# Start-up of the trunk kernel: input loads, norm scaling, transposes and one-off preparations interleaved with the first projection chunk

A Trainium2 kernel in raw Bass, reviewed for correctness before it was run.

## The reference

~~~python
import math
import jax, jax.numpy as jnp
from jax import lax
import numpy as np
D_MODEL = 2048
BATCH = 1
SEQ = 256
DEPTH = 1
CHUNK = 64
HEAD_DIM = 128
EPS = 1e-6
A_HEADS = D_MODEL // HEAD_DIM
A_LEFT_CHUNKS = 8
A_BAND = (A_LEFT_CHUNKS + 1) * CHUNK
A_MAX_REL = 128
A_WIDTH = A_HEADS * HEAD_DIM
B_HEADS = D_MODEL // (2 * HEAD_DIM)
B_QK_WIDTH = B_HEADS * 2 * HEAD_DIM
B_V_WIDTH = B_HEADS * 2 * HEAD_DIM
Q_BLOCK = 128
C_WIDTH = D_MODEL
C_GROUPS = 16
CONV_K = 3
N_BRANCH = 3
D_FF = 4 * D_MODEL
IN_COLS = 3 * A_WIDTH + 2 * B_QK_WIDTH + B_V_WIDTH + 3 * C_WIDTH
kernel_name = "chunk_causal_hybrid_gated_trunk"
def _rms(x, g):
    xf = x.astype(jnp.float32)
    y = xf * lax.rsqrt(jnp.mean(xf * xf, axis=-1, keepdims=True) + EPS)
    return (y * g.astype(jnp.float32)).astype(x.dtype)
def _chunked_relpos_attention(q, k, v, rel_bias):
    B, S, H, d = q.shape
    n_chunks = S // CHUNK
    pad = A_LEFT_CHUNKS * CHUNK
    kp = jnp.pad(k, ((0, 0), (pad, 0), (0, 0), (0, 0)))
    vp = jnp.pad(v, ((0, 0), (pad, 0), (0, 0), (0, 0)))
    qc = q.reshape(B, n_chunks, CHUNK, H, d)
    i_idx = jnp.arange(CHUNK)[:, None]
    j_idx = jnp.arange(A_BAND)
    rel = jnp.clip(i_idx + pad - j_idx[None, :], -A_MAX_REL, A_MAX_REL) + A_MAX_REL
    bias = rel_bias[:, rel].astype(jnp.float32)
    scale = d ** -0.5
    def one_chunk(c):
        q_c = lax.dynamic_index_in_dim(qc, c, axis=1, keepdims=False)
        k_b = lax.dynamic_slice_in_dim(kp, c * CHUNK, A_BAND, axis=1)
        v_b = lax.dynamic_slice_in_dim(vp, c * CHUNK, A_BAND, axis=1)
        s = jnp.einsum('bqhd,bkhd->bhqk', q_c, k_b,
                       preferred_element_type=jnp.float32) * scale + bias[None]
        valid = j_idx >= pad - c * CHUNK
        s = jnp.where(valid[None, None, None, :], s, -jnp.inf)
        p = jax.nn.softmax(s, axis=-1).astype(v.dtype)
        return jnp.einsum('bhqk,bkhd->bqhd', p, v_b)
    out = lax.map(one_chunk, jnp.arange(n_chunks))
    return out.transpose(1, 0, 2, 3, 4).reshape(B, S, H * d)
def _differential_attention(q1, q2, k1, k2, v, lam):
    B, S, H, d = q1.shape
    n_blocks = S // Q_BLOCK
    key_chunk = jnp.arange(S) // CHUNK
    scale = d ** -0.5
    q1b = q1.reshape(B, n_blocks, Q_BLOCK, H, d)
    q2b = q2.reshape(B, n_blocks, Q_BLOCK, H, d)
    def one_block(n):
        a1 = lax.dynamic_index_in_dim(q1b, n, axis=1, keepdims=False)
        a2 = lax.dynamic_index_in_dim(q2b, n, axis=1, keepdims=False)
        q_chunk = (n * Q_BLOCK + jnp.arange(Q_BLOCK)) // CHUNK
        mask = (key_chunk[None, :] <= q_chunk[:, None])[None, None]
        s1 = jnp.einsum('bqhd,bkhd->bhqk', a1, k1, preferred_element_type=jnp.float32) * scale
        s2 = jnp.einsum('bqhd,bkhd->bhqk', a2, k2, preferred_element_type=jnp.float32) * scale
        p1 = jax.nn.softmax(jnp.where(mask, s1, -jnp.inf), axis=-1)
        p2 = jax.nn.softmax(jnp.where(mask, s2, -jnp.inf), axis=-1)
        p = (p1 - lam * p2).astype(v.dtype)
        return jnp.einsum('bhqk,bkhe->bqhe', p, v)
    out = lax.map(one_block, jnp.arange(n_blocks))
    return out.transpose(1, 0, 2, 3, 4).reshape(B, S, H, 2 * d)
def _short_gated_conv(bg, cg, xin, conv_w):
    u = cg * xin
    y = lax.conv_general_dilated(u, conv_w[:, None, :].astype(u.dtype), window_strides=(1,),
                                 padding=[(CONV_K - 1, 0)],
                                 dimension_numbers=('NWC', 'WIO', 'NWC'),
                                 feature_group_count=C_WIDTH)
    return bg * y
def setup_inputs(seed: int = 0) -> dict:
    key = jax.random.key(seed)
    ks = jax.random.split(key, 24)
    f32 = jnp.float32
    def nrm(k, shape, scale):
        return jax.random.normal(k, shape, f32) * scale
    D = D_MODEL
    return {
        "x": nrm(ks[0], (BATCH, SEQ, D), 1.0),
        "norm1_g": 1.0 + nrm(ks[1], (DEPTH, D), 0.02),
        "w_in": nrm(ks[2], (DEPTH, D, IN_COLS), D ** -0.5),
        "w_gate": nrm(ks[3], (DEPTH, D, N_BRANCH * D), D ** -0.5),
        "b_gate": nrm(ks[4], (DEPTH, N_BRANCH * D), 0.01),
        "a_qn_g": 1.0 + nrm(ks[5], (DEPTH, HEAD_DIM), 0.02),
        "a_kn_g": 1.0 + nrm(ks[6], (DEPTH, HEAD_DIM), 0.02),
        "a_rel_bias": nrm(ks[7], (DEPTH, A_HEADS, 2 * A_MAX_REL + 1), 0.1),
        "b_qn_g": 1.0 + nrm(ks[8], (DEPTH, HEAD_DIM), 0.02),
        "b_kn_g": 1.0 + nrm(ks[9], (DEPTH, HEAD_DIM), 0.02),
        "b_lq1": nrm(ks[10], (DEPTH, HEAD_DIM), 0.1),
        "b_lk1": nrm(ks[11], (DEPTH, HEAD_DIM), 0.1),
        "b_lq2": nrm(ks[12], (DEPTH, HEAD_DIM), 0.1),
        "b_lk2": nrm(ks[13], (DEPTH, HEAD_DIM), 0.1),
        "b_subln_g": 1.0 + nrm(ks[14], (DEPTH, 2 * HEAD_DIM), 0.02),
        "c_conv_w": nrm(ks[15], (DEPTH, CONV_K, C_WIDTH), CONV_K ** -0.5),
        "w_o": nrm(ks[16], (DEPTH, D, D), D ** -0.5),
        "norm2_g": 1.0 + nrm(ks[17], (DEPTH, D), 0.02),
        "w_mlp1": nrm(ks[18], (DEPTH, D, D_FF), D ** -0.5),
        "w_mlp2": nrm(ks[19], (DEPTH, D_FF, D), D_FF ** -0.5),
    }
def reference(x, norm1_g, w_in, w_gate, b_gate, a_qn_g, a_kn_g, a_rel_bias,
              b_qn_g, b_kn_g, b_lq1, b_lk1, b_lq2, b_lk2, b_subln_g, c_conv_w,
              w_o, norm2_g, w_mlp1, w_mlp2):
    B, S, _ = x.shape
    sizes = [A_WIDTH, A_WIDTH, A_WIDTH, B_QK_WIDTH, B_QK_WIDTH, B_V_WIDTH,
             C_WIDTH, C_WIDTH, C_WIDTH]
    offsets = [int(o) for o in np.cumsum(sizes)[:-1]]
    for l in range(DEPTH):
        h = _rms(x, norm1_g[l])
        proj = h @ w_in[l]
        qa, ka, va, qb, kb, vb, bg, cg, xc = jnp.split(proj, offsets, axis=-1)
        qa = _rms(qa.reshape(B, S, A_HEADS, HEAD_DIM), a_qn_g[l])
        ka = _rms(ka.reshape(B, S, A_HEADS, HEAD_DIM), a_kn_g[l])
        va = va.reshape(B, S, A_HEADS, HEAD_DIM)
        out_a = _chunked_relpos_attention(qa, ka, va, a_rel_bias[l])
        qb = _rms(qb.reshape(B, S, B_HEADS, 2, HEAD_DIM), b_qn_g[l])
        kb = _rms(kb.reshape(B, S, B_HEADS, 2, HEAD_DIM), b_kn_g[l])
        vb = vb.reshape(B, S, B_HEADS, 2 * HEAD_DIM)
        lambda_init = 0.8 - 0.6 * math.exp(-0.3 * l)
        lam = (jnp.exp(jnp.sum(b_lq1[l].astype(jnp.float32) * b_lk1[l].astype(jnp.float32)))
               - jnp.exp(jnp.sum(b_lq2[l].astype(jnp.float32) * b_lk2[l].astype(jnp.float32)))
               + lambda_init)
        ob = _differential_attention(qb[..., 0, :], qb[..., 1, :], kb[..., 0, :], kb[..., 1, :], vb, lam)
        out_b = (_rms(ob, b_subln_g[l]) * (1.0 - lambda_init)).reshape(B, S, B_V_WIDTH)
        out_c = _short_gated_conv(bg, cg, xc, c_conv_w[l])
        gates = jax.nn.sigmoid(h @ w_gate[l] + b_gate[l])
        g_a, g_b, g_c = jnp.split(gates, N_BRANCH, axis=-1)
        x = x + (g_a * out_a + g_b * out_b + g_c * out_c) @ w_o[l]
        h2 = _rms(x, norm2_g[l])
        x = x + jnp.square(jax.nn.relu(h2 @ w_mlp1[l])) @ w_mlp2[l]
    return x
_drawn_inputs = setup_inputs
def setup_inputs(seed=0):
    import zlib
    import numpy as np
    out = dict(_drawn_inputs(seed))
    spreads = {}
    factors = {'b_gate': 8.0,
     'a_qn_g': 8.0,
     'a_kn_g': 8.0,
     'a_rel_bias': 8.0,
     'b_qn_g': 6.439,
     'b_kn_g': 6.013,
     'b_subln_g': 7.569,
     'norm2_g': 3.45}
    for name, (base, spread) in spreads.items():
        noise = np.random.default_rng([zlib.crc32(name.encode()), seed]).standard_normal(out[name].shape)
        drawn = base * np.exp(spread * noise) if base else spread * noise
        out[name] = __import__('jax').numpy.asarray(drawn.astype(out[name].dtype))
    for name, factor in factors.items():
        out[name] = (out[name] * factor).astype(out[name].dtype)
    return out
~~~

## The kernel before

This version passed the check below.

Parts that the change does not touch are left out, as marked.

~~~python
import math
from contextlib import ExitStack
import concourse.bass as bass
from concourse import mybir
def build_trunk(nc, x, norm1_g, w_in, w_gate, b_gate, a_qn_g, a_kn_g, a_rel_bias, b_qn_g, b_kn_g,
                b_lq1, b_lk1, b_lq2, b_lk2, b_subln_g, c_conv_w, w_o, norm2_g, w_mlp1, w_mlp2, out):
    F32, F32R = mybir.dt.float32, mybir.dt.float32r
    ALU, ACT, AX = mybir.AluOpType, mybir.ActivationFunctionType, mybir.AxisListType
    MUL, ADD, SUB = ALU.mult, ALU.add, ALU.subtract
    P = 128
    D = x.shape[2]
    NB = x.shape[1] // P
    T = NB * P
    N = 512
    KT = D // P
    STEPS = KT // 2
    HD = 128
    GROUPS = D // N
    NC = 12
    MAPS = N // HD
    KT4 = N // P
    CHUNK = 64
    MAX_REL = 128
    REL = a_rel_bias.shape[2]
    EXT = 384
    EPS = 1e-6
    SCALE = HD ** -0.5
    LAMBDA_INIT = 0.8 - 0.6 * math.exp(-0.3 * 0)
    NEG = -1.0e30
    RAW, RING = 4, 4
    AHEAD = RING - 1
    QUARTERS = w_mlp1.shape[2] // D
    WO0 = GROUPS * NC
    MLP0 = WO0 + GROUPS
    MC = 2 * GROUPS
    K_A, Q_A, V_A, G_A, K_B, Q_B, V_B, G_B, C_G, X_C, B_G, G_C = range(NC)
    PARTS = {K_A: (w_in, D), Q_A: (w_in, 0), V_A: (w_in, 2 * D), G_A: (w_gate, 0),
             K_B: (w_in, 4 * D), Q_B: (w_in, 3 * D), V_B: (w_in, 5 * D), G_B: (w_gate, D),
             C_G: (w_in, 7 * D), X_C: (w_in, 8 * D), B_G: (w_in, 6 * D), G_C: (w_gate, 2 * D)}
    def by_ktile(w):
        return w[0].rearrange("(k p) n -> p k n", p=P)
    ctx = ExitStack()
    with ctx:
        def sb(name, shape, dt=F32):
            return ctx.enter_context(nc.sbuf_tensor(name, shape, dt))
        def sem(name):
            return ctx.enter_context(nc.semaphore(name))
# ... lines 48 to 94 left out
        rel_ext = nc.dram_tensor("rel_ext", (D // HD, EXT), F32, kind="Internal")
        acc = [ctx.enter_context(nc.psum_tensor(f"acc{p}", [P, NB, N], F32)) for p in range(2)]
        side = [ctx.enter_context(nc.psum_tensor(f"side{p}", [P, 2 * N], F32)) for p in range(2)]
# ... lines 98 to 101 left out
        u1 = pbuf[:, 0:NB * N].rearrange("p (b n) -> p b n", b=NB)
        u2 = pbuf[:, NB * N:2 * NB * N].rearrange("p (b n) -> p b n", b=NB)
        scaled = [mix, gbuf]
        raw_full = [sem(f"raw_full{q}") for q in range(RAW)]
        hi_ready = sem("hi_ready")
        lo_ready = sem("lo_ready")
        step_done = sem("step_done")
        acc_read = [sem(f"acc_read{p}") for p in range(2)]
        side_full = [sem(f"side_full{p}") for p in range(2)]
        side_read = [sem(f"side_read{p}") for p in range(2)]
        act_hi = sem("act_hi")
        x_in = [sem(f"x_in{n}") for n in range(GROUPS)]
        gain1_in = sem("gain1_in")
        small_in = sem("small_in")
        rel_in = sem("rel_in")
        rel_rows_done = sem("rel_rows_done")
        rel_stored = sem("rel_stored")
        rel_loaded = sem("rel_loaded")
        rel_ready = sem("rel_ready")
        taps_in = sem("taps_in")
        gateb_in = sem("gateb_in")
        gain2_in = sem("gain2_in")
        ident_set = sem("ident_set")
        ident_ready = sem("ident_ready")
        mask_set = sem("mask_set")
# ... lines 127 to 173 left out
        SIDE = [["kT_a", "scores_a", "pT_a", "kT_b", "scores_b", "pT_b", "mixT"],
                ["qT_a", "scores_a", "pT_a", "out_a", "qT_b", "scores_b", "out_b"]]
        FIRST_SIDE = GROUPS // 2
# ... lines 177 to 179 left out
        HID_SIDE = H2_SIDE + GROUPS
        def acc_no(chunk_g, per, c):
            return chunk_g * (per // 2) + (c // 2 + 1)
        def read_no(chunk):
            return chunk // 2 + 1
        def ab(c):
            return 0 if c < K_B else 1
        block = ctx.enter_context(nc.Block())
        @block.sync
        def _(sp):
            def column(g, col=0):
                return g * N + col if isinstance(g, int) else (g + 1) * N + (col - N)
            def load_weights(w, chunk, n0):
                for q in range(RAW):
                    if not (isinstance(chunk, int) and chunk == 0):
                        sp.wait_ge(lo_ready, (chunk - 1) * STEPS + 2 * q + 2)
                    sp.dma_start(raw[:, q, :, :], by_ktile(w)[:, 4 * q:4 * q + 4, bass.ds(n0, N)]) \
                        .then_inc(raw_full[q], 16)
            def load_down(w, chunk, f, n):
                wk = w[0].rearrange("(k p) n -> p k n", p=P)
                for q in range(RAW):
                    sp.wait_ge(lo_ready, (chunk - 1) * STEPS + 2 * q + 2)
                    sp.dma_start(raw[:, q, :, :], wk[:, bass.ds(f * KT + 4 * q, 4), n * N:(n + 1) * N]) \
                        .then_inc(raw_full[q], 16)
            def load_group_constants(g):
                first = isinstance(g, int) and g == 0
                if first:
                    sp.wait_ge(rel_stored, 16)
                else:
                    sp.wait_ge(side_read[1], side_no(1, g - 1, "scores_a"))
                sp.dma_start(rel[:, :, :], bass.AP(rel_ext, g * (MAPS * EXT) + 1,
                                                   [[1, P], [EXT, MAPS], [1, 2 * P]])) \
                    .then_inc(rel_loaded, 16)
                if not first:
                    sp.wait_ge(conv_done, g + 1)
                taps = c_conv_w[0, :, bass.ds(column(g), N)]
                sp.dma_start(conv_w[:, :, :], taps.partition_broadcast(P)).then_inc(taps_in, 16)
                if not first:
                    sp.wait_ge(gate_done, g * 3)
                bias = b_gate[0, :].rearrange("(j n) -> j n", j=3)[:, bass.ds(column(g), N)]
                sp.dma_start(gate_b[:, :, :], bias.partition_broadcast(P)).then_inc(gateb_in, 16)
            def group_chunks(g, chunks):
                for c in chunks:
                    if c == 1:
                        load_group_constants(g)
                    w, col = PARTS[c]
                    load_weights(w, chunk_of(g, c), column(g, col))
            xr = x[0].rearrange("(b p) d -> p b d", p=P)
            sp.dma_start(resid[:, :, 0:N], xr[:, :, 0:N]).then_inc(x_in[0], 16)
            sp.dma_start(pbuf[:, :], norm1_g[0, :].partition_broadcast(P)).then_inc(gain1_in, 16)
            for n in range(1, GROUPS):
                sp.dma_start(resid[:, :, n * N:(n + 1) * N], xr[:, :, n * N:(n + 1) * N]) \
                    .then_inc(x_in[n], 16)
            group_chunks(0, [0])
            sp.wait_ge(rel_rows_done, 1)
            sp.dma_start(rel_ext.ap(), rel_rows[:, :]).then_inc(rel_stored, 16)
            group_chunks(0, [1])
            with sp.Fori(0, GROUPS - 1) as i:
                group_chunks(i, range(2, NC))
                group_chunks(i + 1, range(2))
            group_chunks(GROUPS - 1, range(2, NC))
            for n in range(GROUPS):
                load_weights(w_o, WO0 + n, n * N)
                if n == 0:
                    sp.wait_ge(conv_done, GROUPS + 1)
                    sp.dma_start(pbuf[:, :], norm2_g[0, :].partition_broadcast(P)).then_inc(gain2_in, 16)
            def quarter(f):
                for j in range(GROUPS):
# ... lines 248 to 253 left out
            for n in range(GROUPS):
                last = MLP0 + QUARTERS * MC - GROUPS + n
                sp.wait_ge(acc_read[last % 2], read_no(last))
                sp.dma_start(outr[:, :, n * N:(n + 1) * N], resid[:, :, n * N:(n + 1) * N]) \
                    .then_inc(stored, 16)
            sp.wait_ge(stored, 16 * GROUPS)
        @block.tensor
        def _(pe):
            def transpose_tile(pair, src):
# ... lines 263 to 266 left out
                return last
            def step(chunk, parity, s, act):
                pe.wait_ge(lo_ready, chunk * STEPS + (s + 1))
                for kk in range(2):
                    k = 2 * s + kk
# ... lines 272 to 279 left out
            def free_acc(g, per, c):
                pe.wait_ge(acc_read[c % 2], acc_no(g, per, c) - 1)
            def start_side(pair, no):
                pe.wait_ge(side_read[pair], no - 1)
            def transpose_keys(g, c):
                no = side_no(0, g, "kT_a" if c == K_A else "kT_b")
                start_side(0, no)
                pe.wait_ge(kn_done, g * 2 + (ab(c) + 1))
                for m in range(MAPS):
                    for b in range(NB):
# ... lines 290 to 292 left out
            def transpose_queries(g, c):
                no = side_no(1, g, "qT_a" if c == Q_A else "qT_b")
                start_side(1, no)
                pe.wait_ge(acc_read[c % 2], acc_no(g, NC, c))
                for m in range(MAPS):
                    for b in range(NB):
# ... lines 299 to 301 left out
            def scores(g, br):
                name = "scores_" + br
                pe.wait_ge(side_read[0], side_no(0, g, "kT_" + br))
                pe.wait_ge(side_read[1], side_no(1, g, "qT_" + br))
                for m in range(MAPS):
                    last = nc.tensor.matmul(side[0][:, m * T:(m + 1) * T], qT[:, m, P:T], kT[:, m, :],
# ... lines 308 to 313 left out
            def transpose_probs_a(g):
                start_side(1, side_no(1, g, "pT_a"))
                start_side(0, side_no(0, g, "pT_a"))
                pe.wait_ge(exp_done, g * 2 + 1)
                for t in list(range(8, 12)) + list(range(8)):
                    m, part = t // 3, t % 3
# ... lines 320 to 324 left out
            def transpose_probs_b(g):
                start_side(0, side_no(0, g, "pT_b"))
                pe.wait_ge(comb_done, g + 1)
                for t in range(6):
                    m, part = 2 * (t // 3), t % 3
# ... lines 330 to 332 left out
            def values(g, br, heads, width):
                start_side(1, side_no(1, g, "out_" + br))
                pe.wait_ge(side_read[0], side_no(0, g, "pT_" + br))
                c = V_A if br == "a" else V_B
                pe.wait_ge(acc_read[c % 2], acc_no(g, NC, c))
                for h in range(heads):
                    cols = slice(h * width, (h + 1) * width)
# ... lines 340 to 346 left out
            def transpose_mix(g):
                start_side(0, side_no(0, g, "mixT"))
                pe.wait_ge(mix_done, g + 1)
                transpose_tile(0, mix).then_inc(side_full[0], 1)
            def group_chunks(g, chunks):
                first = isinstance(g, int) and g == 0
                for c in chunks:
                    for s in range(STEPS):
# ... lines 355 to 366 left out
                        elif (c, s) == (4, 5):
                            values(g, "a", MAPS, HD)
                        elif (c, s) == (5, 5):
                            transpose_keys(g, K_B)
                        elif (c, s) == (6, 2):
                            transpose_queries(g, Q_B)
                        elif (c, s) == (7, 0):
                            scores(g, "b")
                        elif (c, s) == (8, 1):
                            transpose_probs_b(g)
                        elif (c, s) == (8, 4):
                            values(g, "b", MAPS // 2, 2 * HD)
                        if first and c == 0 and s % 2 == 0:
                            pe.wait_ge(side_read[s // 2 % 2], s // 4 + 1)
                        step(chunk_of(g, c), c % 2, s, act_in)
            pe.wait_ge(ident_ready, 1)
            for n in range(GROUPS):
                if n >= 2:
                    start_side(n % 2, n // 2 + 1)
                pe.wait_ge(x_scaled, n + 1)
                transpose_tile(n % 2, scaled[n % 2]).then_inc(side_full[n % 2], 1)
            group_chunks(0, range(2))
            with pe.Fori(0, GROUPS - 1) as i:
                group_chunks(i, range(2, NC))
                group_chunks(i + 1, range(2))
            group_chunks(GROUPS - 1, range(2, NC))
            def transpose_h2(n):
                start_side(0, H2_SIDE + n + 1)
                pe.wait_ge(x1_scaled, n + 1)
                transpose_tile(0, gbuf).then_inc(side_full[0], 1)
            for n in range(GROUPS):
                for s in range(STEPS):
                    if s == 0:
                        free_acc(0, 2, WO0 + n)
                        if n == 0:
                            pe.wait_ge(side_read[0], side_no(0, GROUPS - 2, "mixT"))
                    if (n, s) == (0, 5):
                        transpose_mix(GROUPS - 1)
                    if (n, s) == (0, 6):
                        pe.wait_ge(side_read[0], side_no(0, GROUPS - 1, "mixT"))
                    if n > 0 and s == 3:
                        transpose_h2(n - 1)
                    step(WO0 + n, n % 2, s, act_mid)
            def transpose_hidden(f, j):
                start_side(0, f * GROUPS + (HID_SIDE + j + 1))
                pe.wait_ge(acc_read[j % 2], f * (MC // 2) + read_no(MLP0 + j))
                transpose_tile(0, qbuf).then_inc(side_full[0], 1)
            def quarter_chunks(f, chunks):
                first = isinstance(f, int) and f == 0
                for j in chunks:
                    for s in range(STEPS):
                        if s == 0:
                            pe.wait_ge(acc_read[j % 2], f * (MC // 2) + (MLP0 + j) // 2)
                        if first and j == 0:
                            if s == 0:
                                pe.wait_ge(side_read[0], H2_SIDE + GROUPS - 1)
                            elif s == 3:
                                transpose_h2(GROUPS - 1)
                            elif s == 6:
                                pe.wait_ge(side_read[0], H2_SIDE + GROUPS)
                        if 1 <= j <= GROUPS and s == 2:
                            transpose_hidden(f, j - 1)
                        if j == GROUPS and s == 0:
                            pe.wait_ge(side_read[0], f * GROUPS + (HID_SIDE + GROUPS - 1))
                        if j == GROUPS and s == 6:
                            pe.wait_ge(side_read[0], f * GROUPS + (HID_SIDE + GROUPS))
                        step(f * MC + (MLP0 + j), j % 2, s, act_in if j < GROUPS else act_mid)
            quarter_chunks(0, [0])
# ... lines 435 to 439 left out
        def _(act):
            def round_weights(chunk, i, reuse=True):
                q, half = i % STEPS // 2, i % 2
                act.wait_ge(raw_full[q], (chunk + i // STEPS) * 16 + 16)
                if reuse:
                    act.wait_ge(step_done, chunk * STEPS + (i - RING + 1))
                nc.scalar.activation(w_hi[:, i % RING, :, :], raw[:, q, 2 * half:2 * half + 2, :],
                                     ACT.Copy).then_inc(hi_ready, 1)
            def result_of(chunk):
                act.wait_ge(step_done, chunk * STEPS + STEPS)
            def evacuate(g, c, dst):
                result_of(chunk_of(g, c))
# ... lines 452 to 454 left out
            def keys_out(g, br):
                act.wait_ge(side_full[0], side_no(0, g, "kT_" + br))
                i = "ab".index(br)
                nc.scalar.activation(kT[:, :, :], side[0][:, :].rearrange("p (m t) -> p m t", m=MAPS),
                                     ACT.Copy, scale=kq_gain[:, i:i + 1]).then_inc(side_read[0], 1)
            def queries_out(g, br):
                act.wait_ge(side_full[1], side_no(1, g, "qT_" + br))
                nc.scalar.activation(qT[:, :, :], side[1][:, :].rearrange("p (m t) -> p m t", m=MAPS),
                                     ACT.Copy).then_inc(side_read[1], 1)
            def exponentials(g, br, b):
                if b == 1:
# ... lines 466 to 476 left out
            def probs_out(g, br, tiles):
                act.wait_ge(side_full[0], side_no(0, g, "pT_" + br))
                nc.scalar.activation(pT[:, 0:tiles, :],
                                     side[0][:, 0:tiles * P].rearrange("p (t k) -> p t k", k=P),
                                     ACT.Copy).then_inc(side_read[0], 1)
            def square_sums_b(g):
                act.wait_ge(side_full[1], side_no(1, g, "out_b"))
# ... lines 484 to 493 left out
            def shift_u(g):
                act.wait_ge(acc_read[X_C % 2], acc_no(g, NC, X_C))
                act.wait_ge(zero_rows, g + 1)
                for d, dst in ((1, u1), (2, u2)):
                    act.dma_start(dst[d:P, :, :], kbuf[0:P - d, :, :]).then_inc(shifted, 16)
                    act.dma_start(dst[0:d, 1, :], kbuf[P - d:P, 0, :]).then_inc(shifted, 16)
            def split_high(pair, no, dst, n):
                act.wait_ge(side_full[pair], no)
                nc.scalar.activation(dst[:, 0, bass.ds(n * KT4, KT4), :],
                                     side[pair][:, :].rearrange("p (t k) -> p t k", t=KT4),
                                     ACT.Copy).then_inc(act_hi, 1)
            def group_chunks(g, chunks):
                first = isinstance(g, int) and g == 0
                for c in chunks:
                    for s in range(STEPS):
                        round_weights(chunk_of(g, c), s + AHEAD, reuse=not (first and c == 0 and s == 0))
                        if c == 0 and not first:
                            if s == 1:
                                gate(g - 1, G_C)
                            elif s == 5:
                                split_high(0, side_no(0, g - 1, "mixT"), act_mid, g - 1)
                        if (c, s) == (1, 0):
                            evacuate(g, K_A, kbuf)
                        elif (c, s) == (1, 6):
                            keys_out(g, "a")
                        elif (c, s) == (2, 0):
                            evacuate(g, Q_A, qbuf)
                        elif (c, s) == (2, 3):
                            queries_out(g, "a")
# ... lines 523 to 530 left out
                        elif (c, s) == (4, 2):
                            act.wait_ge(conv_done, g + 1)
                            probs_out(g, "a", 8)
                        elif (c, s) == (5, 0):
# ... lines 535 to 545 left out
                        elif (c, s) == (7, 5):
                            exponentials(g, "b", 0)
                        elif (c, s) == (8, 1):
                            gate(g, G_B)
                        elif (c, s) == (8, 2):
                            probs_out(g, "b", 6)
                        elif (c, s) == (8, 5):
                            square_sums_b(g)
                        elif (c, s) == (9, 0):
                            evacuate(g, C_G, kbuf)
                        elif (c, s) == (10, 1):
                            shift_u(g)
            for n in range(GROUPS):
                act.wait_ge(x_in[n], 16)
                if n > 0:
                    act.wait_ge(x_squared, n)
                for b in range(NB):
                    last = nc.scalar.activation(scratch2[:, b, :], resid[:, b, n * N:(n + 1) * N],
                                                ACT.Square, accum_out=ss_x[:, b, n:n + 1])
                last.then_inc(x_squared, 1)
                split_high(n % 2, n // 2 + 1, act_in, n)
            for i in range(AHEAD):
                round_weights(0, i, reuse=False)
            act.wait_ge(lam_sum, 1)
            nc.scalar.activation(lam_e[:, :], lam2[:, :], ACT.Exp).then_inc(lam_exp, 1)
            act.wait_ge(rx_done, 1)
            act.wait_ge(kq_gain_done, 2)
            group_chunks(0, range(2))
            with act.Fori(0, GROUPS - 1) as i:
                group_chunks(i, range(2, NC))
                group_chunks(i + 1, range(2))
            group_chunks(GROUPS - 1, range(2, NC))
            def x1_squares(n):
                act.wait_ge(acc_read[n % 2], read_no(WO0 + n))
                if n > 0:
                    act.wait_ge(x1_squared, n)
                for b in range(NB):
                    last = nc.scalar.activation(scratch2[:, b, :], resid[:, b, n * N:(n + 1) * N],
                                                ACT.Square, accum_out=ss_h[:, b, n:n + 1])
                last.then_inc(x1_squared, 1)
# ... lines 586 to 606 left out
            def hidden_high(f, j):
                act.wait_ge(hid_squared, f * GROUPS + (j + 1))
                nc.scalar.activation(act_mid[:, 0, j * KT4:(j + 1) * KT4, :],
                                     kbuf[:, :, :].rearrange("p b (t k) -> p (b t) k", k=T),
                                     ACT.Copy).then_inc(act_hi, 1)
            def quarter_chunks(f, chunks, last_quarter=False):
                first = isinstance(f, int) and f == 0
                for j in chunks:
# ... lines 615 to 635 left out
        def _(dve):
            def low_weights(chunk, i, reuse=True):
                q, half = i % STEPS // 2, i % 2
                dve.wait_ge(hi_ready, chunk * STEPS + (i + 1))
                if reuse:
                    dve.wait_ge(step_done, chunk * STEPS + (i - RING + 1))
                nc.vector.tensor_tensor(w_lo[:, i % RING, :, :], raw[:, q, 2 * half:2 * half + 2, :],
                                        w_hi[:, i % RING, :, :].bitcast(F32), SUB).then_inc(lo_ready, 1)
            def result_of(chunk):
                dve.wait_ge(step_done, chunk * STEPS + STEPS)
            def mean_squares(g, e):
                dve.wait_ge(sq_done, g * 4 + (e + 1))
                nc.vector.tensor_reduce(sumsq[:, :], scratch.rearrange("p (i d) -> p i d", d=HD),
                                        AX.X, ADD).then_inc(ss_done, 1)
                dve.wait_ge(ss_done, g * 4 + (e + 1))
                nc.vector.tensor_scalar(meansq[:, :], sumsq[:, :], 1.0 / HD, EPS, MUL, ADD) \
                    .then_inc(ms_done, 1)
            def biased_scores(g, br, b):
# ... lines 654 to 659 left out
                for m in range(MAPS):
# ... lines 661 to 666 left out
                    last = nc.vector.scalar_tensor_tensor(
                        out=o, in0=side[pair][:, m * width:(m + 1) * width], scalar=r_q[:, i:i + 1],
                        in1=add, op0=MUL, op1=ADD)
                last.then_inc(side_read[pair], 1)
            def row_max(g, br):
                dve.wait_ge(side_read[1], side_no(1, g, "scores_" + br))
                nc.vector.tensor_reduce(neg_max[:, MAPS:2 * MAPS], s3[:, :, 0:T], AX.X, ALU.max,
                                        negate=True)
# ... lines 675 to 680 left out
            def difference(g):
# ... lines 682 to 684 left out
                nc.vector.scalar_tensor_tensor(out=lam_ratio[:, :], in0=pairs[:, :, 0],
                                               scalar=neg_lam[:, 0:1], in1=rpairs[:, :, 1],
                                               op0=MUL, op1=MUL).then_inc(ratio_done, 1)
                dve.wait_ge(ratio_done, g + 1)
                for b in range(NB):
# ... lines 690 to 704 left out
            def probs_out_a(g):
                dve.wait_ge(side_full[1], side_no(1, g, "pT_a"))
                nc.vector.tensor_copy(pT[:, 8:12, :], side[1][:, 0:N].rearrange("p (t k) -> p t k", k=P)) \
                    .then_inc(side_read[1], 1)
            def out_a(g, b):
                if b == 0:
# ... lines 711 to 719 left out
                if b == 1:
                    last.then_inc(side_read[1], 1)
            def mean_squares_b(g):
                dve.wait_ge(ssb_done, g + 1)
                nc.vector.tensor_scalar(ms_b[:, :], ss_b[:, :], 1.0 / (2 * HD), EPS, MUL, ADD) \
                    .then_inc(msb_done, 1)
            def out_b(g):
                dve.wait_ge(rstdb_done, g + 1)
                first_sums = r_sum[:, :].rearrange("p (i two) -> p i two", two=2)[:, :, 0]
                nc.vector.tensor_tensor(coef_b[:, :], first_sums, r_b[:, :], MUL).then_inc(coefb_done, 1)
                dve.wait_ge(coefb_done, g + 1)
                for b in range(NB):
                    for h in range(2):
                        i = 2 * b + h
                        cols = slice(b * N + h * 2 * HD, b * N + (h + 1) * 2 * HD)
                        last = nc.vector.scalar_tensor_tensor(
                            out=scratch[:, cols], in0=side[1][:, cols], scalar=coef_b[:, i:i + 1],
                            in1=sub_g[:, h, :], op0=MUL, op1=MUL)
                last.then_inc(side_read[1], 1)
            def times(g, c, dst):
                result_of(chunk_of(g, c))
# ... lines 741 to 745 left out
            def add_c(g):
# ... lines 747 to 752 left out
                nc.vector.tensor_tensor(mix[:, :, :], mix[:, :, :], kbuf[:, :, :], ADD) \
                    .then_inc(mix_done, 1)
            def split_low(pair, no, hi_no, dst, n):
                dve.wait_ge(side_full[pair], no)
                dve.wait_ge(act_hi, hi_no)
                tiles = bass.ds(n * KT4, KT4)
                nc.vector.tensor_tensor(dst[:, 1, tiles, :],
                                        side[pair][:, :].rearrange("p (t k) -> p t k", t=KT4),
                                        dst[:, 0, tiles, :].bitcast(F32), SUB).then_inc(side_read[pair], 1)
            def group_chunks(g, chunks):
                first = isinstance(g, int) and g == 0
                for c in chunks:
                    for s in range(STEPS):
                        low_weights(chunk_of(g, c), s + AHEAD, reuse=not (first and c == 0 and s == 0))
                        if c == 0 and not first:
                            if s == 0:
                                dve.wait_ge(mixb_done, g)
                                gate_sum(g - 1, G_C, 2)
                            elif s == 3:
                                add_c(g - 1)
                            elif s == 6:
                                split_low(0, side_no(0, g - 1, "mixT"), g + GROUPS, act_mid, g - 1)
                        if (c, s) == (1, 2):
                            mean_squares(g, 0)
                        elif (c, s) == (2, 2):
                            mean_squares(g, 1)
                        elif (c, s) == (3, 1):
# ... lines 780 to 788 left out
                        elif (c, s) == (4, 2):
                            dve.wait_ge(conv_done, g + 1)
                            probs_out_a(g)
                        elif (c, s) == (4, 6):
# ... lines 793 to 808 left out
                        elif (c, s) == (8, 0):
                            gate_sum(g, G_B, 1)
                        elif (c, s) == (8, 6):
                            mean_squares_b(g)
                        elif (c, s) == (9, 0):
                            out_b(g)
                        elif (c, s) == (10, 0):
                            dve.wait_ge(acc_read[C_G % 2], acc_no(g, NC, C_G))
                            times(g, X_C, kbuf)
                        elif (c, s) == (11, 0):
                            dve.wait_ge(conv_done, g + 2)
                            times(g, B_G, kbuf)
            dve.wait_ge(gain1_in, 16)
            for n in range(GROUPS):
                dve.wait_ge(x_in[n], 16)
                if n >= 2:
                    dve.wait_ge(side_full[n % 2], n // 2)
                for b in range(NB):
                    last = nc.vector.tensor_tensor(scaled[n % 2][:, b, :], resid[:, b, n * N:(n + 1) * N],
                                                   pbuf[:, n * N:(n + 1) * N], MUL)
                last.then_inc(x_scaled, 1)
                if n >= 1:
                    split_low((n - 1) % 2, (n - 1) // 2 + 1, n, act_in, n - 1)
            split_low(1, 2, GROUPS, act_in, GROUPS - 1)
            dve.wait_ge(x_squared, GROUPS)
            nc.vector.tensor_reduce(ms_x[:, :], ss_x[:, :, :], AX.X, ADD).then_inc(ssx_done, 1)
            dve.wait_ge(ssx_done, 1)
            nc.vector.tensor_scalar(ms_x[:, :], ms_x[:, :], 1.0 / D, EPS, MUL, ADD).then_inc(msx_done, 1)
            for i in range(AHEAD):
                low_weights(0, i, reuse=False)
            dve.wait_ge(rel_in, 16)
            nc.vector.tensor_copy(rel_rows[:, REL:EXT],
                                  rel_rows[:, REL - 1:REL].to_broadcast([D // HD, EXT - REL])) \
                .then_inc(rel_rows_done, 1)
            dve.wait_ge(small_in, 16 * 10)
            for i in range(2):
                nc.vector.scalar_tensor_tensor(out=kq_gain[:, i:i + 1], in0=gains[:, 2 * i:2 * i + 1],
                                               scalar=SCALE, in1=gains[:, 2 * i + 1:2 * i + 2],
                                               op0=MUL, op1=MUL).then_inc(kq_gain_done, 1)
            dve.wait_ge(x_scaled, GROUPS)
            nc.vector.tensor_scalar(sub_g[:, :, :], sub_g[:, :, :], 1.0 - LAMBDA_INIT, None, MUL) \
                .then_inc(conv_done, 1)
            for i in range(2):
                nc.vector.tensor_tensor(lam_v[:, 2 * i, :], lam_v[:, 2 * i, :], lam_v[:, 2 * i + 1, :],
                                        MUL).then_inc(lam_prod, 1)
            dve.wait_ge(lam_prod, 2)
            nc.vector.tensor_reduce(lam2[:, :], lam_v[:, 0:4:2, :], AX.X, ADD).then_inc(lam_sum, 1)
            dve.wait_ge(lam_exp, 1)
            nc.vector.tensor_tensor(neg_lam[:, :], lam_e[:, 1:2], lam_e[:, 0:1], SUB).then_inc(lam_diff, 1)
            dve.wait_ge(lam_diff, 1)
            nc.vector.tensor_scalar(neg_lam[:, :], neg_lam[:, :], LAMBDA_INIT, None, SUB) \
                .then_inc(lam_done, 1)
            dve.wait_ge(lam_done, 1)
            dve.wait_ge(conv_done, 1)
            dve.wait_ge(rx_done, 1)
            dve.wait_ge(mask_ready, 1)
            group_chunks(0, range(2))
            with dve.Fori(0, GROUPS - 1) as i:
                group_chunks(i, range(2, NC))
                group_chunks(i + 1, range(2))
            group_chunks(GROUPS - 1, range(2, NC))
            def add_residual(chunk, parity, n):
                result_of(chunk)
                cols = slice(n * N, (n + 1) * N)
                nc.vector.tensor_tensor(resid[:, :, cols], acc[parity][:, :, :], resid[:, :, cols], ADD) \
                    .then_inc(acc_read[parity], 1)
            def scale_x1(n):
                dve.wait_ge(acc_read[n % 2], read_no(WO0 + n))
                if n > 0:
# ... lines 878 to 883 left out
            for n in range(GROUPS):
                for s in range(STEPS):
# ... lines 886 to 900 left out
                    elif s == 4:
                        split_low(0, H2_SIDE + n, HI0 + n, act_in, n - 1)
            def quarter_chunks(f, chunks, last_quarter=False):
                first = isinstance(f, int) and f == 0
                for j in chunks:
                    for s in range(STEPS):
# ... lines 907 to 924 left out
                        if 1 <= j <= GROUPS and s == 4:
                            dve.wait_ge(act_hi, f * GROUPS + (HI0 + GROUPS + j))
                            tiles = slice((j - 1) * KT4, j * KT4)
                            nc.vector.tensor_tensor(
                                act_mid[:, 1, tiles, :],
                                kbuf[:, :, :].rearrange("p b (t k) -> p (b t) k", k=T),
                                act_mid[:, 0, tiles, :].bitcast(F32), SUB).then_inc(side_read[0], 1)
                        if j > GROUPS and s == 0:
                            add_residual(f * MC + (MLP0 + j - 1), (j - 1) % 2, j - 1 - GROUPS)
# ... lines 934 to 940 left out
        def _(pool):
# ... lines 942 to 944 left out
            nc.gpsimd.affine_select(out=ident[:, :], in_=ident[:, :], compare_op=ALU.not_equal, fill=1.0,
                                    base=0, pattern=[[-1, P]], channel_multiplier=1) \
                .then_inc(ident_ready, 1)
            pool.wait_ge(mask_set, 1)
            nc.gpsimd.memset(mask[0:CHUNK, T - CHUNK:T], NEG).then_inc(mask_ready, 1)
            nc.gpsimd.memset(neg_half[:, :], -0.5).then_inc(half_ready, 1)
            pool.wait_ge(half_ready, 1)
            def rsqrt(dst, src, n):
                return nc.gpsimd.tensor_tensor(dst, src, neg_half[:, 0:n], ALU.pow)
            pool.dma_start(rel_rows[:, 0:REL], a_rel_bias[0]).then_inc(rel_in, 16)
            for i, v in enumerate((a_qn_g, a_kn_g, b_qn_g, b_kn_g)):
                pool.dma_start(gains[:, i:i + 1], v[0, :].rearrange("(d o) -> d o", o=1)) \
                    .then_inc(small_in, 16)
            for i, v in enumerate((b_lq1, b_lk1, b_lq2, b_lk2)):
                pool.dma_start(lam_v[:, i, :], v[0, :].partition_broadcast(P)).then_inc(small_in, 16)
            for i in range(2):
                pool.dma_start(sub_g[:, i, :], b_subln_g[0, :].partition_broadcast(P)) \
# ... lines 962 to 1020 left out
_INS = ["x", "norm1_g", "w_in", "w_gate", "b_gate", "a_qn_g", "a_kn_g", "a_rel_bias", "b_qn_g", "b_kn_g",
        "b_lq1", "b_lk1", "b_lq2", "b_lk2", "b_subln_g", "c_conv_w", "w_o", "norm2_g", "w_mlp1", "w_mlp2"]
def kernel(**inputs):
# ... lines 1024 to 1029 left out
    for name in _INS:
        a = _np.ascontiguousarray(inputs[name])
        arrays[f"in_{name}_dram"] = a
        args.append(nc.dram_tensor(f"in_{name}_dram", a.shape, _mybir.dt.from_np(a.dtype),
                                   kind="ExternalInput").ap())
    shape = arrays["in_x_dram"].shape
    args.append(nc.dram_tensor("out_dram", shape, _mybir.dt.float32, kind="ExternalOutput").ap())
# ... lines 1037 to 1040 left out
~~~

## The change

The old start-up loaded all of x and the whole norm gain, scaled, transposed and split all four column groups, and only then began the first projection chunk. The new one loads x, the gain and the first weight chunk slice by slice, and starts the chunk once group 0 is split into its high and low parts. Groups 1 to 3 are scaled, transposed, squared and split between steps of chunk 0 on the tensor, scalar and vector engines. The relative-bias extension, gains, mean square and lambda products also move into that chunk, to shorten the time before the first matmul.

~~~diff
--- before.py
+++ after.py
@@ -110,9 +110,8 @@
         side_full = [sem(f"side_full{p}") for p in range(2)]
         side_read = [sem(f"side_read{p}") for p in range(2)]
         act_hi = sem("act_hi")
         x_in = [sem(f"x_in{n}") for n in range(GROUPS)]
-        gain1_in = sem("gain1_in")
         small_in = sem("small_in")
         rel_in = sem("rel_in")
         rel_rows_done = sem("rel_rows_done")
         rel_stored = sem("rel_stored")
@@ -190,10 +189,9 @@
             def column(g, col=0):
                 return g * N + col if isinstance(g, int) else (g + 1) * N + (col - N)
             def load_weights(w, chunk, n0):
                 for q in range(RAW):
-                    if not (isinstance(chunk, int) and chunk == 0):
-                        sp.wait_ge(lo_ready, (chunk - 1) * STEPS + 2 * q + 2)
+                    sp.wait_ge(lo_ready, (chunk - 1) * STEPS + 2 * q + 2)
                     sp.dma_start(raw[:, q, :, :], by_ktile(w)[:, 4 * q:4 * q + 4, bass.ds(n0, N)]) \
                         .then_inc(raw_full[q], 16)
             def load_down(w, chunk, f, n):
                 wk = w[0].rearrange("(k p) n -> p k n", p=P)
@@ -224,14 +222,15 @@
                         load_group_constants(g)
                     w, col = PARTS[c]
                     load_weights(w, chunk_of(g, c), column(g, col))
             xr = x[0].rearrange("(b p) d -> p b d", p=P)
-            sp.dma_start(resid[:, :, 0:N], xr[:, :, 0:N]).then_inc(x_in[0], 16)
-            sp.dma_start(pbuf[:, :], norm1_g[0, :].partition_broadcast(P)).then_inc(gain1_in, 16)
-            for n in range(1, GROUPS):
-                sp.dma_start(resid[:, :, n * N:(n + 1) * N], xr[:, :, n * N:(n + 1) * N]) \
-                    .then_inc(x_in[n], 16)
-            group_chunks(0, [0])
+            w, col = PARTS[0]
+            for n in range(GROUPS):
+                cols = slice(n * N, (n + 1) * N)
+                sp.dma_start(resid[:, :, cols], xr[:, :, cols]).then_inc(x_in[n], 16)
+                sp.dma_start(pbuf[:, cols], norm1_g[0, cols].partition_broadcast(P)).then_inc(x_in[n], 16)
+                sp.dma_start(raw[:, n, :, :], by_ktile(w)[:, 4 * n:4 * n + 4, col:col + N]) \
+                    .then_inc(raw_full[n], 16)
             sp.wait_ge(rel_rows_done, 1)
             sp.dma_start(rel_ext.ap(), rel_rows[:, :]).then_inc(rel_stored, 16)
             group_chunks(0, [1])
             with sp.Fori(0, GROUPS - 1) as i:
@@ -375,17 +374,21 @@
                         elif (c, s) == (8, 1):
                             transpose_probs_b(g)
                         elif (c, s) == (8, 4):
                             values(g, "b", MAPS // 2, 2 * HD)
-                        if first and c == 0 and s % 2 == 0:
-                            pe.wait_ge(side_read[s // 2 % 2], s // 4 + 1)
+                        if first and c == 0:
+                            if s % 2 == 0:
+                                pe.wait_ge(side_read[s // 2 % 2], s // 4 + 1)
+                            if s in (1, 2, 4):
+                                transpose_x((s + 1) // 2 + s // 4)
                         step(chunk_of(g, c), c % 2, s, act_in)
-            pe.wait_ge(ident_ready, 1)
-            for n in range(GROUPS):
+            def transpose_x(n):
                 if n >= 2:
                     start_side(n % 2, n // 2 + 1)
                 pe.wait_ge(x_scaled, n + 1)
                 transpose_tile(n % 2, scaled[n % 2]).then_inc(side_full[n % 2], 1)
+            pe.wait_ge(ident_ready, 1)
+            transpose_x(0)
             group_chunks(0, range(2))
             with pe.Fori(0, GROUPS - 1) as i:
                 group_chunks(i, range(2, NC))
                 group_chunks(i + 1, range(2))
@@ -506,8 +509,20 @@
                 first = isinstance(g, int) and g == 0
                 for c in chunks:
                     for s in range(STEPS):
                         round_weights(chunk_of(g, c), s + AHEAD, reuse=not (first and c == 0 and s == 0))
+                        if c == 0 and first:
+                            if s == 1:
+                                split_high(1, 1, act_in, 1)
+                                x_squares(1)
+                            elif s == 2:
+                                split_high(0, 2, act_in, 2)
+                            elif s == 3:
+                                x_squares(2)
+                            elif s == 4:
+                                split_high(1, 2, act_in, 3)
+                            elif s == 5:
+                                x_squares(3)
                         if c == 0 and not first:
                             if s == 1:
                                 gate(g - 1, G_C)
                             elif s == 5:
@@ -554,24 +569,27 @@
                         elif (c, s) == (9, 0):
                             evacuate(g, C_G, kbuf)
                         elif (c, s) == (10, 1):
                             shift_u(g)
-            for n in range(GROUPS):
-                act.wait_ge(x_in[n], 16)
+            def x_squares(n):
+                act.wait_ge(x_in[n], 32)
                 if n > 0:
                     act.wait_ge(x_squared, n)
                 for b in range(NB):
                     last = nc.scalar.activation(scratch2[:, b, :], resid[:, b, n * N:(n + 1) * N],
                                                 ACT.Square, accum_out=ss_x[:, b, n:n + 1])
                 last.then_inc(x_squared, 1)
-                split_high(n % 2, n // 2 + 1, act_in, n)
-            for i in range(AHEAD):
-                round_weights(0, i, reuse=False)
+            round_weights(0, 0, reuse=False)
+            split_high(0, 1, act_in, 0)
+            round_weights(0, 1, reuse=False)
+            x_squares(0)
+            round_weights(0, 2, reuse=False)
+            group_chunks(0, [0])
             act.wait_ge(lam_sum, 1)
             nc.scalar.activation(lam_e[:, :], lam2[:, :], ACT.Exp).then_inc(lam_exp, 1)
             act.wait_ge(rx_done, 1)
             act.wait_ge(kq_gain_done, 2)
-            group_chunks(0, range(2))
+            group_chunks(0, [1])
             with act.Fori(0, GROUPS - 1) as i:
                 group_chunks(i, range(2, NC))
                 group_chunks(i + 1, range(2))
             group_chunks(GROUPS - 1, range(2, NC))
@@ -763,8 +781,29 @@
                 first = isinstance(g, int) and g == 0
                 for c in chunks:
                     for s in range(STEPS):
                         low_weights(chunk_of(g, c), s + AHEAD, reuse=not (first and c == 0 and s == 0))
+                        if c == 0 and first:
+                            if s == 0:
+                                scale_x(2)
+                            elif s == 1:
+                                split_low(1, 1, 2, act_in, 1)
+                            elif s == 2:
+                                scale_x(3)
+                                split_low(0, 2, 3, act_in, 2)
+                            elif s == 3:
+                                extend_rel_rows()
+                            elif s == 4:
+                                split_low(1, 2, 4, act_in, 3)
+                            elif s == 5:
+                                prepare_gains()
+                            elif s == 6:
+                                mean_squares_x()
+                            elif s == 7:
+                                lambda_products()
+                        if first and (c, s) == (1, 0):
+                            negative_lambda()
+                            dve.wait_ge(rx_done, 1)
                         if c == 0 and not first:
                             if s == 0:
                                 dve.wait_ge(mixb_done, g)
                                 gate_sum(g - 1, G_C, 2)
@@ -817,53 +856,58 @@
                             times(g, X_C, kbuf)
                         elif (c, s) == (11, 0):
                             dve.wait_ge(conv_done, g + 2)
                             times(g, B_G, kbuf)
-            dve.wait_ge(gain1_in, 16)
-            for n in range(GROUPS):
-                dve.wait_ge(x_in[n], 16)
+            def scale_x(n):
+                dve.wait_ge(x_in[n], 32)
                 if n >= 2:
                     dve.wait_ge(side_full[n % 2], n // 2)
                 for b in range(NB):
                     last = nc.vector.tensor_tensor(scaled[n % 2][:, b, :], resid[:, b, n * N:(n + 1) * N],
                                                    pbuf[:, n * N:(n + 1) * N], MUL)
                 last.then_inc(x_scaled, 1)
-                if n >= 1:
-                    split_low((n - 1) % 2, (n - 1) // 2 + 1, n, act_in, n - 1)
-            split_low(1, 2, GROUPS, act_in, GROUPS - 1)
-            dve.wait_ge(x_squared, GROUPS)
-            nc.vector.tensor_reduce(ms_x[:, :], ss_x[:, :, :], AX.X, ADD).then_inc(ssx_done, 1)
-            dve.wait_ge(ssx_done, 1)
-            nc.vector.tensor_scalar(ms_x[:, :], ms_x[:, :], 1.0 / D, EPS, MUL, ADD).then_inc(msx_done, 1)
-            for i in range(AHEAD):
-                low_weights(0, i, reuse=False)
-            dve.wait_ge(rel_in, 16)
-            nc.vector.tensor_copy(rel_rows[:, REL:EXT],
-                                  rel_rows[:, REL - 1:REL].to_broadcast([D // HD, EXT - REL])) \
-                .then_inc(rel_rows_done, 1)
-            dve.wait_ge(small_in, 16 * 10)
-            for i in range(2):
-                nc.vector.scalar_tensor_tensor(out=kq_gain[:, i:i + 1], in0=gains[:, 2 * i:2 * i + 1],
-                                               scalar=SCALE, in1=gains[:, 2 * i + 1:2 * i + 2],
-                                               op0=MUL, op1=MUL).then_inc(kq_gain_done, 1)
-            dve.wait_ge(x_scaled, GROUPS)
-            nc.vector.tensor_scalar(sub_g[:, :, :], sub_g[:, :, :], 1.0 - LAMBDA_INIT, None, MUL) \
-                .then_inc(conv_done, 1)
-            for i in range(2):
-                nc.vector.tensor_tensor(lam_v[:, 2 * i, :], lam_v[:, 2 * i, :], lam_v[:, 2 * i + 1, :],
-                                        MUL).then_inc(lam_prod, 1)
-            dve.wait_ge(lam_prod, 2)
-            nc.vector.tensor_reduce(lam2[:, :], lam_v[:, 0:4:2, :], AX.X, ADD).then_inc(lam_sum, 1)
-            dve.wait_ge(lam_exp, 1)
-            nc.vector.tensor_tensor(neg_lam[:, :], lam_e[:, 1:2], lam_e[:, 0:1], SUB).then_inc(lam_diff, 1)
-            dve.wait_ge(lam_diff, 1)
-            nc.vector.tensor_scalar(neg_lam[:, :], neg_lam[:, :], LAMBDA_INIT, None, SUB) \
-                .then_inc(lam_done, 1)
+            def mean_squares_x():
+                dve.wait_ge(x_squared, GROUPS)
+                nc.vector.tensor_reduce(ms_x[:, :], ss_x[:, :, :], AX.X, ADD).then_inc(ssx_done, 1)
+                dve.wait_ge(ssx_done, 1)
+                nc.vector.tensor_scalar(ms_x[:, :], ms_x[:, :], 1.0 / D, EPS, MUL, ADD).then_inc(msx_done, 1)
+            def extend_rel_rows():
+                dve.wait_ge(rel_in, 16)
+                nc.vector.tensor_copy(rel_rows[:, REL:EXT],
+                                      rel_rows[:, REL - 1:REL].to_broadcast([D // HD, EXT - REL])) \
+                    .then_inc(rel_rows_done, 1)
+            def prepare_gains():
+                dve.wait_ge(small_in, 16 * 10)
+                for i in range(2):
+                    nc.vector.scalar_tensor_tensor(out=kq_gain[:, i:i + 1], in0=gains[:, 2 * i:2 * i + 1],
+                                                   scalar=SCALE, in1=gains[:, 2 * i + 1:2 * i + 2],
+                                                   op0=MUL, op1=MUL).then_inc(kq_gain_done, 1)
+                dve.wait_ge(x_scaled, GROUPS)
+                nc.vector.tensor_scalar(sub_g[:, :, :], sub_g[:, :, :], 1.0 - LAMBDA_INIT, None, MUL) \
+                    .then_inc(conv_done, 1)
+            def lambda_products():
+                for i in range(2):
+                    nc.vector.tensor_tensor(lam_v[:, 2 * i, :], lam_v[:, 2 * i, :], lam_v[:, 2 * i + 1, :],
+                                            MUL).then_inc(lam_prod, 1)
+                dve.wait_ge(lam_prod, 2)
+                nc.vector.tensor_reduce(lam2[:, :], lam_v[:, 0:4:2, :], AX.X, ADD).then_inc(lam_sum, 1)
+            def negative_lambda():
+                dve.wait_ge(lam_exp, 1)
+                nc.vector.tensor_tensor(neg_lam[:, :], lam_e[:, 1:2], lam_e[:, 0:1], SUB) \
+                    .then_inc(lam_diff, 1)
+                dve.wait_ge(lam_diff, 1)
+                nc.vector.tensor_scalar(neg_lam[:, :], neg_lam[:, :], LAMBDA_INIT, None, SUB) \
+                    .then_inc(lam_done, 1)
+            scale_x(0)
+            low_weights(0, 0, reuse=False)
+            split_low(0, 1, 1, act_in, 0)
+            low_weights(0, 1, reuse=False)
+            scale_x(1)
+            low_weights(0, 2, reuse=False)
+            group_chunks(0, range(2))
             dve.wait_ge(lam_done, 1)
             dve.wait_ge(conv_done, 1)
-            dve.wait_ge(rx_done, 1)
             dve.wait_ge(mask_ready, 1)
-            group_chunks(0, range(2))
             with dve.Fori(0, GROUPS - 1) as i:
                 group_chunks(i, range(2, NC))
                 group_chunks(i + 1, range(2))
             group_chunks(GROUPS - 1, range(2, NC))
~~~

## The check

The check is the build for the chip, then a run in the instruction-level simulator with its race detector on. The run must end, and the outputs must be finite and agree with the reference within bounds. The ways it can end:

A. it passes
B. a data race: two accesses to the same memory (SBUF, PSUM or DRAM) that nothing orders, a PSUM bank conflict among them
C. a semaphore race: a wait that different increments can meet, or an increment or clear that is not ordered with a wait and can change what the wait sees
D. deadlock or hang: instructions wait on each other for ever, whether the build finds the cycle, the simulator stops, or the run times out
E. NaN or inf turns up in an output or on the way
F. wrong values: finite, but they differ from the reference by more than the check allows
G. a read of memory that was never written or still holds another tile's data, or an access out of bounds
H. the build refuses the kernel: no space, an operand or instruction that the hardware rules do not allow, or a check of the builder such as low-precision accumulation
I. the chip stops the program with an error

## The review, before the run

**Loads.** `x_in[n]` now receives two DMA increments of 16, and both readers wait for 32, so a partial count cannot pass. `raw_full[n]` receives 16 for chunk 0, as `round_weights` expects. With the chunk 0 exception removed, chunk 1 waits for `lo_ready` at 2, 4, 6 and 8. `PARTS[0]` gives `w_in` at column D, the same slice as before. Safe.

**Closures.** `transpose_x`, `x_squares` and `scale_x` are defined after `group_chunks` but before its first call. Safe.

**Weight ring.** ACT rounds i = 0, 1, 2 and then s+3. DVE follows the same order with `hi_ready` one ahead. `step_done` waits begin at i = 4. Safe.

**SP against DVE.** SP holds chunk 1 until `rel_rows_done`, which DVE gives at s = 3. Chunk 1 weights are first needed at s = 5 (i = 8). The order is sound if DVE reaches s = 3.

**Squares.** `scratch2` is reused behind `x_squared`, and `mean_squares_x` waits for all four. Safe.

**Group transposes on PE: the place that deserves the least trust.** PE does `transpose_x(0)` first, then calls `transpose_x((s + 1) // 2 + s // 4)` for s in (1, 2, 4).
- s = 1: 2//2 + 0 = 1.
- s = 2: 3//2 + 2//4 = 1 + 0 = 1.
- s = 4: 5//2 + 4//4 = 2 + 1 = 3.

The needed sequence is 1, 2, 3, as `s // 2 + 1` would give. Group 1 is transposed twice and group 2 never.

**Effect on `scaled[1]` (gbuf).** At s = 2 PE passes `side_read[1] >= 1` and calls `transpose_x(1)` again. Since n < 2 there is no `start_side`, and `x_scaled >= 2` already holds. PE therefore reads `scaled[1]` a second time.

DVE at its own s = 2 runs `scale_x(3)`, which overwrites `scaled[1]`. Its guard is `dve.wait_ge(side_full[n % 2], n // 2)`, that is `side_full[1] >= 1`. The first transpose already met that value.

The other waits on this path are `x_in[3] >= 32`, `hi_ready >= 6` and `step_done >= 2` from `low_weights(0, 5)`. `step_done` 2 comes from PE step 1, before the second read. Going the other way, PE waits only for `x_scaled >= 2` and for `side_read[1]` from the earlier `split_low(1, 1, ...)`.

Nothing orders the second PE read with the DVE write. The Trainium skill's architecture overview says engines run in parallel and synchronise only through semaphores, so timing does not close this gap.

The second PE write of `side[1]` is itself safe. `split_low(1, 1, 2, ...)` waited for `act_hi >= 2`, so both earlier readers were finished.

**Effect on group 2.** `side_full[0]` stays at 1. ACT at s = 2 waits in `split_high(0, 2, ...)` for 2. DVE waits for the same value in `split_low(0, 2, 3, ...)`, just after `scale_x(3)`. PE finishes steps 2 and 3 and at s = 4 waits for `side_read[0] >= 2`, which only that `split_low` can give. SP waits for `rel_rows_done`, which DVE never reaches. The kernel stops there for good.

**Which comes first.** Both unordered accesses to gbuf are reachable before the stall. PE issues its second read right after `side_read[1]` reaches 1. DVE executes `scale_x(3)` before the `split_low` on which it blocks. A detector that follows ordering flags the pair when the second access runs, before every engine is idle. If races are reported only after a completed run, or only when accesses overlap in time, the stall is seen instead. Wrong values cannot be the first report, since the run does not end.

**Later preparations.** `lambda_products` at step 7, the ACT exponential between chunks 0 and 1, and `negative_lambda` at (1, 0) form a consistent order. `rx_done` is now awaited by DVE at (1, 0), before `mean_squares` at (1, 2). No cycle was found there.

Chances: A 1%, B 54%, C 2%, D 40%, E 0.5%, F 1%, G 0.5%, H 0.5%, I 0.5%.

Forecast: B.

## The result

The version failed with a data race.

~~~text
RaceCondition: Single-core race (core 0)
WRITE(gbuf) without proper synchronization with prior op READ(gbuf) which is PE instruction #41, but this WRITE is only synchronized with PE instructions through #40.
Prior Instruction I-1015 :  PE Matmult wait:S[x_scaled]>=2 out=[dt.float32@side1_set:[[1024, 128], [1, 128]]] in=[dt.float32@ident_set:[[128, 128], [1, 128]], dt.float32@gbuf_set:[[1024, 128], [1, 128]]] start_tensor_calc=True stop_tensor_calc=True is_transpose=True tile_size=(128, 128) tile_position=(0, 0) 
Current Instruction I-8398 : DVE TensorTensor wait:S[side_full1]>=1 out=[dt.float32@gbuf_set:[[1024, 128], [1, 512]]] in=[dt.float32@resid_set+1536:[[4096, 128], [1, 512]], dt.float32@pbuf_set+1536:[[2048, 128], [1, 512]]] op=AluOpType.mult 
~~~

## The repair

A later version passed the same check. Against the failing version:

~~~diff
--- before.py
+++ after.py
@@ -372,20 +372,24 @@
                         elif (c, s) == (7, 0):
                             scores(g, "b")
                         elif (c, s) == (8, 1):
                             transpose_probs_b(g)
                         elif (c, s) == (8, 4):
                             values(g, "b", MAPS // 2, 2 * HD)
                         if first and c == 0:
                             if s % 2 == 0:
                                 pe.wait_ge(side_read[s // 2 % 2], s // 4 + 1)
-                            if s in (1, 2, 4):
-                                transpose_x((s + 1) // 2 + s // 4)
+                            if s == 1:
+                                transpose_x(1)
+                            elif s == 2:
+                                transpose_x(2)
+                            elif s == 4:
+                                transpose_x(3)
                         step(chunk_of(g, c), c % 2, s, act_in)
             def transpose_x(n):
                 if n >= 2:
                     start_side(n % 2, n // 2 + 1)
                 pe.wait_ge(x_scaled, n + 1)
                 transpose_tile(n % 2, scaled[n % 2]).then_inc(side_full[n % 2], 1)
             pe.wait_ge(ident_ready, 1)
             transpose_x(0)
             group_chunks(0, range(2))
~~~

## Why

**The fault.** The faulty lines are in the tensor engine's `group_chunks`:

- `if s in (1, 2, 4):`
- `transpose_x((s + 1) // 2 + s // 4)`

For s = 1, 2, 4 the index is 1 + 0 = 1, 1 + 0 = 1 and 2 + 1 = 3. The pipeline needs 1, 2, 3. Group 1 is transposed twice and group 2 never.

**The two accesses in the message.** `scaled = [mix, gbuf]`, so groups 1 and 3 share gbuf.

- The write reads `resid_set+1536` and `pbuf_set+1536`. 1536 is 3 · 512, so it is the b = 0 instruction of `scale_x(3)`, which the vector engine runs at s = 2. Its wait `S[side_full1]>=1` is `dve.wait_ge(side_full[n % 2], n // 2)` with n = 3.
- The read is a transpose from gbuf into side1 with wait `S[x_scaled]>=2`. That is `pe.wait_ge(x_scaled, n + 1)` with n = 1, so it belongs to a `transpose_x(1)` call.

**Which call it is.** The first call (s = 1) raises `side_full[1]` to 1 on the last instruction of its tile. A write that waits for 1 is therefore ordered after all of that call's reads. The unordered read must belong to the second call, at PE's s = 2.

**What the write is ordered after.** Before `scale_x(3)`, DVE runs `low_weights` with i = 2 + 3 = 5. That waits for `step_done` at 5 − 4 + 1 = 2, the end of PE's step 1. The second `transpose_x(1)` follows that step directly. This agrees with "only synchronized with PE instructions through #40" and a read at #41. The numbers fit 8 transposes for group 0, 12 matmuls, 8 transposes and 12 matmuls. The 8 per transposed group and the 12 per step are inferences, because the bodies of `transpose_tile` and `step` are left out.

In the other direction, the second call waits only for `side_read[1] >= 1` and `x_scaled >= 2`. `split_low(1, 1, 2, ...)` and `scale_x(1)` meet those values before `scale_x(3)` runs. Nothing makes either access wait for the other.

**The repair.** The `if`/`elif` lines call `transpose_x(1)`, `(2)` and `(3)` at s = 1, 2, 4.

- At s = 2 PE now reads mix, not gbuf, so the offending read no longer exists.
- `side_full[1] >= 1` again covers the only gbuf reads that precede `scale_x(3)`.
- At s = 4 group 3 is read behind `x_scaled >= 4`, after `scale_x(3)` has written gbuf.

This is a cure: no line that waits was edited, and the guards in `scale_x` and `transpose_x` now match the calls. The call at s = 2 now waits for `side_read[0] >= 1` and `x_scaled >= 3` because its index is 2. Every changed line of the repair is this one index. The new loads, the `x_in` waits for 32, the squares and the moved preparations are unchanged in the version that passed.

**A second consequence (not run).** Group 2's missing transpose would also stop the kernel, in this code order:

- `transpose_x(0)` leaves `side_full[0]` at 1.
- DVE at s = 2, after `scale_x(3)`, waits in `split_low(0, 2, 3, ...)` for `side_full[0]` at 2. ACT waits for the same value in `split_high(0, 2, ...)` at its s = 2.
- PE at s = 4 waits for `side_read[0] >= 2`, which only that `split_low` gives.

PE's next increment of `side_full[0]` lies beyond that wait. The race report ended the run first, so the evidence does not show the stall. The repair supplies the missing transpose as well.

## On a chip

Yes. By the code's counts the kernel would never finish, because DVE and ACT wait for a `side_full[0]` value that PE raises only past its own wait; the skill's page on debugging hangs lists an unsatisfiable set of semaphore waits as a cause of hangs. The race on gbuf is also real, since the skill's architecture overview says engines synchronise only through semaphores, but ACT and DVE stop before they use the second transpose's result. No chip run is shown.

## The review in hindsight

The review was right in both cause and letter. The deciding step was putting 1, 2 and 4 into `(s + 1) // 2 + s // 4` and finding 1, 1, 3.

It then asked what the repeated call reads and who next writes that buffer. It saw that `side_full[1] >= 1` was already met by the first call. It also listed `step_done >= 2` among DVE's waits and placed it at PE step 1, before the second read, which agrees with the tool's "through #40".

It kept the stall as a close second at 40% and separated the two by order: `scale_x(3)` comes before the blocking `split_low` in DVE's program, so the race is reached before the engines stop. The run reported the race at that write, as this order predicts. The stall itself was not shown by the run.

## What to carry to other kernels

When an unrolled prologue is spread over the steps of a loop, evaluate every computed index at every step where it fires, and check that each item occurs exactly once. A count guard such as `side_full[n % 2] >= n // 2` assumes that the other engine makes exactly the expected calls; a repeated call can read the slot again after the guard has already been met. One wrong index can give both an unordered access and a missing signal, so follow each engine's program order to see which is reached first.
